# A change to a kernel

A Trainium2 kernel in raw Bass. Each change is traced through the code before it is run; then its result is given, and at the end why.

## The inputs

From the reference program:

~~~python
D_MODEL = 1024
BATCH = 1
SEQ = 512
DEPTH = 2
DEC_BATCH = 8
DEC_SEQ = 8
PAST_LEN = 2048
PAGE_SIZE = 128
N_EVEN = (DEPTH + 1) // 2
N_ODD = DEPTH // 2
RMS_EPS = 1e-6
D_A = D_MODEL // 2
POOL_WINDOWS = (2, 4, 8, 16)
POOL_GROUP = D_A // len(POOL_WINDOWS)
POOL_HIST = max(POOL_WINDOWS) - 1
H_B = 4
HD_B = 64
D_B = H_B * 2 * HD_B
Q_BLOCK = 128
D_C = D_MODEL // 2
CONV_W = 3
D_WINDOWS = ((128, 1), (512, 4), (2048, 16))
H_DG = 8
HD_D = 64
D_DG = H_DG * HD_D
D_FF = 4 * D_MODEL
D_IN_AB = D_A + 3 * D_B
D_IN_CD = 3 * D_C + 3 * len(D_WINDOWS) * D_DG
D_MIX_AB = D_A + D_B
D_MIX_CD = D_C + D_DG
kernel_name = "hybrid_pool_diffattn_shortconv_dilated_step"
_drawn_inputs = setup_inputs
def setup_inputs(seed: int = 0) -> dict:
    key = jax.random.key(seed)
    ks = jax.random.split(key, 24)
    f32 = jnp.float32
    n_pages = PAST_LEN // PAGE_SIZE
    n_pool = (DEC_BATCH * n_pages * 5) // 4
    def nrm(k, shape, scale=1.0):
        return jax.random.normal(k, shape, f32) * scale
    page_table = jax.random.permutation(ks[0], n_pool)[:DEC_BATCH * n_pages].reshape(DEC_BATCH, n_pages).astype(jnp.int32)
    d_bufs = [nrm(ks[1 + g], (N_ODD, DEC_BATCH, min(w, PAST_LEN), 2, H_DG, HD_D)) for g, (w, _) in enumerate(D_WINDOWS)]
    return {
        'x_prompt': nrm(ks[4], (BATCH, SEQ, D_MODEL)),
        'x_sample': nrm(ks[5], (DEC_BATCH, DEC_SEQ, D_MODEL)),
        'state_a_pool': nrm(ks[6], (N_EVEN, DEC_BATCH, POOL_HIST, D_A)),
        'cache_b_kv': nrm(ks[7], (N_EVEN, n_pool, PAGE_SIZE, 2, H_B, 2 * HD_B)),
        'state_c_conv': nrm(ks[8], (N_ODD, DEC_BATCH, CONV_W - 1, D_C)),
        'cache_d0_kv': d_bufs[0],
        'cache_d1_kv': d_bufs[1],
        'cache_d2_kv': d_bufs[2],
        'page_table': page_table,
        'norm_mix_g': 1.0 + nrm(ks[9], (DEPTH, D_MODEL), 0.05),
        'norm_mlp_g': 1.0 + nrm(ks[10], (DEPTH, D_MODEL), 0.05),
        'norm_out_g': 1.0 + nrm(ks[11], (D_MODEL,), 0.05),
        'w_in_ab': nrm(ks[12], (N_EVEN, D_MODEL, D_IN_AB), D_MODEL ** -0.5),
        'w_out_ab': nrm(ks[13], (N_EVEN, D_MIX_AB, D_MODEL), D_MIX_AB ** -0.5),
        'a_mix': nrm(ks[14], (N_EVEN, len(POOL_WINDOWS), POOL_GROUP, POOL_GROUP), POOL_GROUP ** -0.5),
        'a_scale': 1.0 + nrm(ks[15], (N_EVEN, D_A), 0.1),
        'b_lam': nrm(ks[16], (N_EVEN, 4, HD_B), 0.1),
        'b_subln_g': 1.0 + nrm(ks[17], (N_EVEN, 2 * HD_B), 0.05),
        'w_in_cd': nrm(ks[18], (N_ODD, D_MODEL, D_IN_CD), D_MODEL ** -0.5),
        'w_out_cd': nrm(ks[19], (N_ODD, D_MIX_CD, D_MODEL), D_MIX_CD ** -0.5),
        'c_conv_w': nrm(ks[20], (N_ODD, CONV_W, D_C), CONV_W ** -0.5),
        'w_up': nrm(ks[21], (DEPTH, D_MODEL, D_FF), D_MODEL ** -0.5),
        'w_down': nrm(ks[22], (DEPTH, D_FF, D_MODEL), D_FF ** -0.5),
    }
def setup_inputs(seed=0):
    import zlib
    import numpy as np
    out = dict(_drawn_inputs(seed))
    spreads = {}
    factors = {}
    for name, (base, spread) in spreads.items():
        noise = np.random.default_rng([zlib.crc32(name.encode()), seed]).standard_normal(out[name].shape)
        drawn = base * np.exp(spread * noise) if base else spread * noise
        out[name] = __import__('jax').numpy.asarray(drawn.astype(out[name].dtype))
    for name, factor in factors.items():
        out[name] = (out[name] * factor).astype(out[name].dtype)
    return out
~~~

## The kernel

This version passes the check below. Parts that the changes do not touch are left out, as marked.

~~~python
from contextlib import ExitStack, contextmanager
import numpy as np
import concourse.bass as bass
from concourse import mybir
F32 = mybir.dt.float32
F32R = mybir.dt.float32r
I32 = mybir.dt.int32
ALU = mybir.AluOpType
ACT = mybir.ActivationFunctionType
AX = mybir.AxisListType
ds = bass.ds
P = 128
D = 1024
KT_N = D // P
SEQ, NB, TS = 512, 8, 8
NS = NB * TS
# ... lines 17 to 23 left out
WIN, DIL = (128, 512, 2048), (1, 4, 16)
FF = 4 * D
T_AB, T_OA, T_M0 = 0, 16, 24
T_CD = T_M0 + 64
# ... lines 28 to 96 left out
def build(nc, a):
    with ExitStack() as ctx:
        sem = lambda name: ctx.enter_context(nc.semaphore(name))
        pp = [ctx.enter_context(nc.psum_tensor(f"pp{i}", [P, 1024], F32)) for i in range(4)]
        bank = [pp[i // 2][:, 512 * (i % 2):512 * (i % 2) + 512] for i in range(8)]
# ... lines 102 to 106 left out
        ctx.enter_context(nc.sbuf_tensor("whole_map", [P, total], F32))
        base = (base + 31) // 32 * 32
        def at(name, word, words, dt=F32):
            assert word + words <= total, (name, word + words, total)
            return nc.alloc_sbuf_tensor_at(name, [P, words], dt, offset=base + 4 * word)
        def tiles(t, n, first=0):
            return t[:, first * N:(first + n) * N].rearrange("p (k n) -> p k n", n=N)
        W_X, W_A, W_B = 0, KT_N * N, 3 * KT_N * N
# ... lines 115 to 146 left out
        W_BH, W_BL = W_B + 4 * N, W_B + KT_N * N + 4 * N
        W_V, W_K, W_Q, W_E = W_S, W_S + 2048, W_S + 3072, W_S + 6144
# ... lines 149 to 152 left out
        kring = [at("kring0", W_B, 2048), at("kring1", W_A + 2048, 2048)]
        vring = [at("vring0", W_B + KT_N * N, 2048), at("vring1", W_A + 6144, 2048)]
        kring_v, vring_v = ([t[:, :].rearrange("p (g f) -> p g f", g=4) for t in r] for r in (kring, vring))
        v_all = at("v_all", W_V, 2048)[:, :].rearrange("p (c f) -> p c f", c=4)
        k_tok = [at(f"k_tok{i}", W_K + 512 * i, 512) for i in range(2)]
# ... lines 158 to 160 left out
        v_s = qkv_s[:, :, 512:1024]
# ... lines 162 to 175 left out
        orun0 = at("orun0", W_TMP + N, 1024)
        pool_a = at("pool_a", W_Q + 1024, 2 * 528)[:, :].rearrange("p (i c) -> p i c", i=2)
        pool_s = at("pool_s", W_Q + 1024 + 1056, 2 * 184)[:, :].rearrange("p (i b c) -> p i b c", i=2, b=NB)
# ... lines 179 to 192 stand in the diff
        pt_s1, e_s1 = at("pt_s1", W_K, 512), at("e_s1", W_K + 512, 512)
        conv_tok, conv_rows = at("conv_tok", W_E, 512), at("conv_rows", W_E, 512)
        q_st1 = [q_st, at("q_st1", W_E + 512, 384)[:, :].rearrange("p (g i c) -> p g i c", g=3, i=4)]
# ... lines 196 to 213 left out
        s_const, s_x, s_gain, s_lam, s_hist, s_page = (sem(n) for n in
            ("const_loaded", "x_loaded", "gains_loaded", "lam_loaded", "hist_loaded", "pages_loaded"))
        raw_loaded = [sem(f"raw_loaded{i}") for i in range(2)]
        whi_ready, wlo_ready = sem("whi_ready"), sem("wlo_ready")
        tile_done, acc_free = sem("tile_done"), sem("acc_free")
        ahi_ready, a_ready = sem("ahi_ready"), sem("a_ready")
        bhi_ready, b_ready = sem("bhi_ready"), sem("b_ready")
        xsq_ready, sqs_done = sem("xsq_ready"), sem("sqs_done")
        ms_ready, v_ready, sqrt_ready = sem("ms_ready"), sem("v_ready"), sem("sqrt_ready")
        gain_ps, gain_ready, xt_ps, x_ready = sem("gain_ps"), sem("gain_ready"), sem("xt_ps"), sem("x_ready")
        sq_up = sem("sq_up")
        dve_step, pool_step = sem("dve_step"), sem("pool_step")
        lam_e, lam_d = sem("lam_e"), sem("lam_d")
# ... lines 227 to 232 stand in the diff
            ("hist_ps", "hist_done", "rows_ps", "rows_done", "rows_out"))
        pm_ready, mix_ps, mix_done = sem("pm_ready"), sem("mix_ps"), sem("mix_done")
        p0_s, p0_m, p0_e, p0_a, p0_t, p0_at, p0_pv, p0_o = (sem(f"p0_{n}") for n in
            ("s", "m", "e", "a", "t", "at", "pv", "o"))
        p1_s, p1_m, p1_e, p1_t, p1_pt, p1_pv, p1_o = (sem(f"p1_{n}") for n in
            ("s", "m", "e", "t", "pt", "pv", "o"))
        sub_sq, sub_ms, sub_v, sub_r, sub_d, sub_b, sub_t = (sem(f"sub_{n}") for n in
            ("sq", "ms", "v", "r", "d", "b", "t"))
        S0 = {n: sem(f"sa0_{n}") for n in
              ("k00", "k01", "k10", "k11", "v00", "v01", "v10", "v11", "q", "kt_ps", "kt_a", "kt_d", "s", "neg", "e",
               "pt_ps", "pt", "o_ps", "o", "fin", "fin_ps", "fin_d")}
        k1_loaded = [sem(f"k1_loaded{i}") for i in range(NK)]
        v1_loaded = [sem(f"v1_loaded{i}") for i in range(NV)]
        s1_q, s1_kt_ps, s1_kt_a, s1_kt_d, s1_s, s1_neg, s1_e, s1_pt_ps, s1_pt, s1_o_ps, s1_o, s1_fin, s1_fin_ps, s1_fin_d = (
            sem(f"s1_{n}") for n in ("q", "kt_ps", "kt_a", "kt_d", "s", "neg", "e", "pt_ps", "pt", "o_ps", "o", "fin",
                                     "fin_ps", "fin_d"))
        x_spilled, od_hi = sem("x_spilled"), sem("od_hi")
        cb_ps, cb_done, cb_low, cb_x, cb_e, cb_s, cb_c, cb_u = (sem(f"cb_{n}") for n in
            ("ps", "done", "low", "x", "e", "s", "c", "u"))
        y_ready, yt_ps, yt_done = sem("y_ready"), sem("yt_ps"), sem("yt_done")
        q_zero, rtok_ready = sem("q_zero"), sem("rtok_ready")
# ... lines 254 to 261 left out
        GO = (2, 1, 0)
        items1, duos1 = [], []
        for g in GO:
# ... lines 265 to 271 left out
        PAIRS1 = [range(0, duos1[3]), range(duos1[3], duos1[7]), range(duos1[7], duos1[11])]
# ... lines 273 to 300 left out
        def at_least(engine, semaphore, value):
            if not isinstance(value, int) or value > 0:
                engine.wait_ge(semaphore, value)
# ... lines 304 to 308 left out
        def load_block(eng, kv, b, i, half):
            slot, ring, done = i % 2, (kring_v, vring_v)[kv], S0[f"{'kv'[kv]}{i % 2}{half}"]
# ... lines 311 to 313 left out
            if kv == 0:
                at_least(eng, S0["kt_ps"], b * 16 + (4 * (i - 2) + p1))
            else:
                at_least(eng, S0["o_ps"], b * NB0 + (i - 1 if i >= 2 else i + 3 - NB0))
            for p in range(p0, p1):
                eng.dma_start(ring[slot][:, p, :],
                              a["cache_b_kv"][0][ds(page[p - p0], 1)].rearrange("o t v h e -> (o t) v (h e)")
                              [:, kv, :]).then_inc(done, 16)
        def loaded(b, i):
            return (2 * b + 1 + i // 2) * 32
        def load_page(eng, kv, j):
            g, b, cols = STEPS[PAGE_STEP[j]]
            s_ = cols[j - PAGE0[PAGE_STEP[j]]]
            src = a[f"cache_d{g}_kv"][0][b].rearrange("(i s) v h e -> i s v (h e)", s=DIL[g])[:, s_, kv, :]
            if kv == 0:
                if j >= NK:
                    eng.wait_ge(s1_kt_ps, j - NK + 1)
                eng.dma_start(kring1[j % NK][:, :], src).then_inc(k1_loaded[j % NK], 16)
            else:
                if j >= NV:
                    eng.wait_ge(s1_o_ps, PAGE_STEP[j - NV] + 1)
# ... lines 335 to 342 stand in the diff
            def unit(w, col, n, slot, wait=True):
                if wait:
# ... lines 345 to 347 left out
            def matrix(w, t0, n_tiles, first=0):
                if n_tiles // 4 - first == 1:
                    for s in range(2):
                        unit(w, 512 * first + 256 * s, t0 // 2 + 2 * first + s, s)
                    return
                with sp.Fori(first, n_tiles // 4) as i:
# ... lines 354 to 367 left out
            def cache_blocks():
# ... lines 369 to 372 left out
                            load_block(sp, 0, *after, half)
                for half in range(2):
# ... lines 375 to 381 stand in the diff
                        if not stored[n]:
# ... lines 383 to 389 stand in the diff
                            elif g == 0:
                                dst = v
                            elif g == 1:
                                dst = v.rearrange("(l r) f -> r l f", r=4)[c]
# ... lines 394 to 403 stand in the diff
                             a[n].rearrange("l (k p) -> (l k) p", p=P)).then_inc(s_gain, 16)
            sp.dma_start(gain_rows[32:40, :], a["norm_out_g"].rearrange("(k p) -> k p", p=P)).then_inc(s_gain, 16)
# ... lines 406 to 410 left out
            sp.dma_start(x_tok[0:NS, 4, :], a["x_sample"].rearrange("b t d -> (b t) d")).then_inc(s_x, 16)
# ... lines 412 to 421 left out
            matrix(w_ab, T_AB, 16, first=1)
# ... lines 423 to 426 left out
            sp.dma_start(a["new_pool_sample"][0][:, 7:15, :], e2[0][NS:P, :]).then_inc(rows_out, 16)
# ... lines 428 to 434 left out
            def cd_unit(n):
                if n < 18:
                    unit(w_cd, 1536 + 1536 * GO[n // 6] + 256 * (n % 6), T_CD // 2 + n, n % 2)
                elif n < 24:
                    unit(w_cd, (512, 1024, 0, 768, 1280, 256)[n - 18], T_CD // 2 + n, n % 2)
                else:
                    unit(w_oc, 256 * (n - 24), T_CD // 2 + n, n % 2)
# ... lines 442 to 445 left out
            sp.wait_ge(tile_done, T_CD)
            for j in range(NK):
                load_page(sp, 0, j)
            for j in range(NV):
# ... lines 450 to 456 left out
            for i in range(36):
                if i % 2 == 0:
                    cd_unit(8 + i // 2)
                if 3 <= i < N_ST + 3:
                    for j in range(PAGE0[i - 3] + NV, min(PAGE0[i - 2] + NV, PAGE0[N_ST])):
                        load_page(sp, 1, j)
                if i < N_ST:
                    for j in range(PAGE0[i] + NK, min(PAGE0[i + 1] + NK, PAGE0[N_ST])):
                        load_page(sp, 0, j)
                if i == 11:
                    store_tokens(2, a["new_d1_prompt"], a["new_d1_sample"], 1)
                if i == 23:
# ... lines 469 to 475 stand in the diff
            for j in range(2):
                sp.dma_start(a["new_conv_sample"][0][:, j, :], conv_rows[NS + 6 + j:P:8, :]).then_inc(rows_out, 16)
# ... lines 478 to 480 left out
            for t in range(5):
# ... lines 482 to 484 left out
                else:
                    sp.dma_start(a["y_sample"].rearrange("b t d -> (b t) d"), y_tok[0:NS, t, :]).then_inc(outs[2], 16)
            sp.wait_ge(outs[2], 80)
# ... lines 488 to 494 stand in the diff
                def four(G, first):
                    for q in range(4):
                        s = q % 2
                        pe.wait_ge(wlo_ready, G * 4 + (q + 1))
                        pe.wait_ge(acc_free, G * 4 + (q + 1))
                        for at_, k in enumerate(order):
                            if first and q == 0:
                                pe.wait_ge(ready, ready_base + (at_ + 1))
                            for n, (w, m) in enumerate(((whi_v, m_hi), (whi_v, m_lo), (wlo_v, m_hi))):
                                for h in range(2):
                                    last = pe.matmul(acc_h[s][:, h, :], w[s][:, k, :], m[:, k, NH * h:NH * h + NH],
                                                     start=(at_ == 0 and n == 0),
                                                     stop=(at_ == KT_N - 1 and n == 2))
                        last.then_inc(tile_done, 1)
                        if hook and first and q == 0:
# ... lines 510 to 533 left out
            def token_major(T, k_tiles, v_tiles, g):
                for c in range(5):
                    for kv, (ps, done) in enumerate(((tk_ps, tk_done), (tv_ps, tv_done))):
                        bk = bank[4 + c % 2 + 2 * kv]
                        if c >= 2:
                            pe.wait_ge(done, 5 * T + c - 1)
                        rows = P if c < 4 else NS
                        for i in range(4):
                            tile = (k_tiles, v_tiles)[kv][:, i, :]
                            src = proj_cols(tile[:, 0:SEQ], g, c) if c < 4 else tile[:, SEQ:N]
                            last = pe.transpose(bk[0:rows, P * i:P * i + P], src, ident)
                        last.then_inc(ps, 1)
            def sample_attention(other_work):
# ... lines 547 to 572 left out
                def values(b, i):
                    pe.wait_ge(S["pt"], b * NB0 + (i + 1))
                    at_least(pe, S["o"], b * NB0 + i)
                    parts = chunks(i)
# ... lines 577 to 611 left out
            for k in range(KT_N):
                if k >= 2:
                    pe.wait_ge(x_ready, k - 1)
                for t in range(5):
                    rows = P if t < 4 else NS
# ... lines 617 to 626 left out
            pe.wait_ge(acc_free, 2 + T_AB + 4)
# ... lines 628 to 631 left out
            pe.wait_ge(acc_free, 2 + T_AB + 16)
# ... lines 633 to 677 left out
            pe.wait_ge(tk_done, 5)
# ... lines 679 to 705 left out
            def tile(T, beside_k=None):
                s = T % 2
                pe.wait_ge(wlo_ready, T + 1)
                pe.wait_ge(acc_free, T + 1)
# ... lines 710 to 726 left out
            def group_scores(its, banks):
                g, c, _, heads, keys = items1[its[0]]
                w = P * len(keys)
                for j, t in enumerate(heads):
                    for it, bk in zip(its, banks):
                        r = 64 * items1[it][2]
                        k = pk[r:r + 64, 12 + t, 0:SEQ]
                        k = k[:, P * keys[0]:P * keys[0] + w] if g == 0 else proj_cols(k, g, c)
                        q = pk[r:r + 64, 4 * GO.index(g) + t, 0:SEQ]
                        ins = pe.matmul(bk[:, w * j:w * j + w], proj_cols(q, g, c), k, start=True, stop=True)
                        if t == heads[-1]:
                            ins.then_inc(p1_s, 1)
            def group_weights(it, bk):
                pe.wait_ge(p1_e, it + 1)
                for t in range(4):
                    last = pe.transpose(bk[:, P * t:P * t + P], e_p1[it % 4][:, P * t:P * t + P], ident)
                last.then_inc(p1_t, 1)
            def group_product(pair, bk):
                _, _, _, heads, keys = items1[2 * pair]
                pe.wait_ge(p1_pt, 2 * pair + 2)
                for j, t in enumerate(heads):
                    for k, kc in enumerate(keys):
                        for par in range(2):
                            at_, head = P * (len(keys) * j + k), 2 * t + par
                            last = pe.matmul(bk[64 * par:64 * par + 64, P * t:P * t + P],
                                             v_all[:, kc, 64 * head:64 * head + 64],
                                             pt_l1[(2 * pair + par) % 4][:, at_:at_ + P],
                                             start=(k == 0), stop=(k == len(keys) - 1))
# ... lines 755 to 761 stand in the diff
                    pe.wait_ge(s1_kt_a, KT_A[end])
                    pe.wait_ge(s1_kt_d, KT_D[end])
                    pe.wait_ge(s1_e, end - 1)
# ... lines 765 to 777 stand in the diff
                                pe.wait_ge(p1_pt, it - 1)
                            group_weights(it, bank[4 + it % 2])
                    if s >= 3:
# ... lines 781 to 787 stand in the diff
                        group_product(p, bank[6 + d % 2])
            def s_keys(i, p):
                j = PAGE0[i] + p
                on_dve = p % 2 == 1
                pe.wait_ge(k1_loaded[j % NK], 16 * (j // NK + 1))
                if i >= 24:
                    at_least(pe, s1_kt_a, KT_A[i])
                    pe.wait_ge(s1_o, i - 2)
                elif on_dve:
                    at_least(pe, s1_kt_d, KT_D[i] + p // 2)
                    at_least(pe, s1_o, i - 2)
                else:
                    at_least(pe, s1_kt_a, KT_A[i] + p // 2)
                bk = S1_KT[on_dve or i >= 24]
                for t in range(4):
                    last = pe.transpose(bk[:, P * t:P * t + P], kring1[j % NK][:, P * t:P * t + P], ident)
                last.then_inc(s1_kt_ps, 1)
            def s_scores(i):
# ... lines 806 to 809 left out
                at_least(pe, s1_kt_d, KT_D[i + 1])
                at_least(pe, s1_e, i)
                np_ = len(cols)
                for t in range(4):
                    last = pe.matmul(S1_SC[32 * t:32 * t + 32, 0:P * np_], q[:, g, t, :], kt1[:, t, 0:np_, :],
                                     start=True, stop=True)
                if i >= 24:
                    for g2 in range(3):
                        for t in range(4):
                            last = pe.matmul(S1_SC[32 * t:32 * t + 32, P + NS * g2:P + NS * g2 + NS], q[:, g2, t, :],
                                             k_s[:, g2, t, :], start=True, stop=True)
                last.then_inc(s1_s, 1)
            def s_weights(i):
                pe.wait_ge(s1_e, i + 1)
                at_least(pe, s1_pt, i)
                for n in range(4):
                    at_ = P * n if i < 24 or n == 0 else P + NS * (n - 1)
                    last = pe.transpose(S1_WT[:, P * n:P * n + P], e_s1[:, at_:at_ + P], ident)
                last.then_inc(s1_pt_ps, 1)
            def s_values(i):
# ... lines 830 to 835 left out
                for n in range(4):
                    if n < len(cols):
                        j, w = PAGE0[i] + n, P
                        pe.wait_ge(v1_loaded[j % NV], 16 * (j // NV + 1))
# ... lines 840 to 851 left out
            def z_rows(n):
                pe.wait_ge(acc_free, 2 + T_CD + 36 + (4, 10)[n])
# ... lines 854 to 896 left out
            def transpose_result(t):
                rows = P if t < 4 else NS
# ... lines 899 to 907 left out
            for t in range(5):
                rows = P if t < 4 else NS
# ... lines 910 to 913 left out
            pe.wait_ge(acc_free, 2 + T_END)
# ... lines 915 to 917 left out
        def _(dve):
# ... lines 919 to 952 left out
            def to_proj(group0=0):
                def evac(G, i, q):
                    dst = proj[:, ds(i * (4 * N) + (4 * group0 + q) * N, N)].rearrange("p (h c) -> p h c", h=2)
                    dve.tensor_tensor(dst, acc_h[q % 2], r_h, ALU.mult).then_inc(acc_free, 1)
                return evac
            def up(G, i, q):
                j = q % 2
                z = zbuf[:, N * j:N * j + N]
                dve.tensor_tensor(z.rearrange("p (h c) -> p h c", h=2), acc_h[j], r_h, ALU.mult).then_inc(acc_free, 1)
                dve.wait_ge(acc_free, G * 4 + (q + 3))
                dve.scalar_tensor_tensor(out=sqbuf[:, N * j:N * j + N], in0=z, scalar=0.0, in1=z, op0=ALU.max,
                                         op1=ALU.mult).then_inc(sq_up, 1)
            def up_post(b0):
                def post(G, i, q):
                    dve.wait_ge(bhi_ready, b0 + i * 4 + (q + 1))
                    at_ = ds(i * (4 * N) + q * N, N)
                    dve.tensor_tensor(b_lo[:, at_], sqbuf[:, N * (q % 2):N * (q % 2) + N], b_hi[:, at_].bitcast(F32),
                                      ALU.subtract).then_inc(b_ready, 1)
                return post
            def down(G, i, q):
                xt = x[:, ds(i * (4 * N) + q * N, N)].rearrange("p (h c) -> p h c", h=2)
                dve.tensor_tensor(xt, xt, acc_h[q % 2], ALU.add).then_inc(acc_free, 1)
# ... lines 975 to 982 left out
            def result_post(G, i, q):
                k = 4 * i + q
                dve.wait_ge(acc_free, 2 + T_M1 + 56 + k + 1)
                dve.tensor_scalar(y_feat[:, N * k:N * k + N], xk[:, k, :], gains[:, G_OUT + k:G_OUT + k + 1], None,
                                  ALU.mult).then_inc(y_ready, 1)
            def mlp(L, t0):
# ... lines 989 to 994 left out
                dense(lambda i: i + (G0 + 12), 2, up, up_post(24 + fb))
                if L == 0:
# ... lines 997 to 1004 stand in the diff
                    dst, rows = (v_all[:, c, :], P) if c < 4 else (v_s[0:NS, g, :], NS)
                    dve.tensor_copy(dst, bank[6 + c % 2][0:rows, :]).then_inc(tv_done, 1)
            def sample_attention(orun, stat, other_work):
# ... lines 1008 to 1016 left out
                def maximum(b, i):
                    dve.wait_ge(S["s"], b * NB0 + (i + 1))
                    sb, w = SCORES, 512 if i < 4 else NS
                    if i == 4:
                        sv = sb[:, 0:NS]
                        mv = cc("selfm").rearrange("p (g n) -> p g n", g=3)
                        link(dve.tensor_tensor(sv, sv, mv[:, 0, ds(b * (-8) + 56, NS)], ALU.add))
# ... lines 1024 to 1073 left out
            dve.tensor_scalar(dummy[:, :], cc("ones")[:, 0:1], 1.0, None, ALU.mult).then_inc(acc_free, 2)
# ... lines 1075 to 1099 left out
            dve.wait_ge(acc_free, 2 + T_AB + 16)
# ... lines 1101 to 1166 left out
            def evac_streams(q):
                L0 = NH // 16
                dst = dst_tile(0, q)
# ... lines 1170 to 1174 left out
                project(0, q, dst[:, SEQ:N], a1[:, SEQ - NH:NH], rnorm[:, SEQ:N]).then_inc(acc_free, 1)
            def halves_of(v):
                return v.rearrange("p (h c) -> p h c", h=2)
            def evac_conv(q):
                kind, k = conv_tile(q)
                c, z, y = vt[:, k % 2, :], vt[:, 2 + k % 2, :], pk[:, 12 + k, :]
                if kind == "c":
                    dve.tensor_tensor(halves_of(c), acc_h[q % 2], r_h, ALU.mult).then_inc(acc_free, 1)
                elif kind == "h":
                    dve.tensor_tensor(halves_of(z), acc_h[q % 2], halves_of(c), ALU.mult).then_inc(acc_free, 1)
                else:
                    dve.tensor_tensor(halves_of(y), acc_h[q % 2], halves_of(y), ALU.mult).then_inc(acc_free, 1)
            def gate(q):
                _, k = conv_tile(q)
                c = vt[:, k % 2, :]
                dve.wait_ge(acc_free, 2 + T_CD + 36 + q + 1)
                link(dve.tensor_tensor(c, c, rnorm[:, :], ALU.mult))
            def convolution(k):
# ... lines 1193 to 1195 left out
                dve.wait_ge(acc_free, 2 + T_CD + 36 + (3, 4, 9, 10)[k])
# ... lines 1197 to 1205 left out
            def group_maximum(it, bk):
                g, c, par, heads, keys = items1[it]
                dve.wait_ge(p1_s, it + 1)
                sv = bk.rearrange("p (h n) -> p h n", h=len(heads))
                name = "g2m" if g == 2 else "prev" if len(keys) == 2 else "causal"
                mask = con[:, C[name][0]:C[name][0] + P * len(keys)]
                link(dve.tensor_tensor(sv, sv, mask.unsqueeze(1).broadcast_to([P, len(heads), P * len(keys)]), ALU.add))
                h = 4 * par + heads[0]
                dve.tensor_reduce(neg1[:, g, c, h:h + len(heads)], sv, AX.X, ALU.max, negate=True).then_inc(p1_m, 1)
            def group_output(d, bk):
                dve.wait_ge(p1_pv, duos1[d])
                gi, c = d // 4, d % 4
                o = pk[:, 4 * gi:4 * gi + 4, 0:SEQ]
                dst = (o.rearrange("p i (l r) -> p r i l", r=4)[:, c, :, :] if GO[gi] == 1
# ... lines 1220 to 1231 stand in the diff
            neg_at = lambda i: neg_s[:, 8 * part1(i) + STEPS[i][1]:8 * part1(i) + STEPS[i][1] + 1]
            def s_keys(i, p):
                dve.wait_ge(s1_kt_ps, PAGE0[i] + p + 1)
                dve.tensor_copy(kt1[:, :, p, :], bank[7].rearrange("p (i n) -> p i n", i=4)).then_inc(s1_kt_d, 1)
            def s_maximum(i):
                g, b, _ = STEPS[i]
                j, w = part1(i), 512 if i < 24 else P + 3 * NS
# ... lines 1239 to 1245 left out
                else:
                    link(dve.tensor_tensor(S1_SC[:, 0:8], S1_SC[:, 0:8], cc("g0m"), ALU.add))
                    sv = S1_SC[:, P:w].rearrange("p (g n) -> p g n", n=NS)
                    mv = cc("selfm").rearrange("p (g n) -> p g n", g=3)
                    link(dve.tensor_tensor(sv, sv, mv[:, :, 56 - 8 * b:56 - 8 * b + NS], ALU.add))
# ... lines 1251 to 1270 left out
            def statistics(n, g):
                dve.wait_ge(cb_ps, 3 * n + g + 1)
                src, dst = bank[4][0:8, :].rearrange("p (c n) -> p c n", c=4), (nm, sm)[n][g][0:8, :]
# ... lines 1274 to 1310 left out
            def lo(k, src):
                dve.tensor_tensor(blk[:, k, :], src, bhk[:, k, :].bitcast(F32), ALU.subtract).then_inc(b_ready, 1)
# ... lines 1313 to 1324 left out
            def low_parts():
                for k in range(2):
                    dve.wait_ge(bhi_ready, 40 + k + 1)
                    lo(k, pk[:, 12 + k, :])
                dve.wait_ge(s1_fin_ps, 1)
                dve.tensor_copy(pk[:, 8:12, SEQ:N].rearrange("p i (b t) -> p i b t", b=NB),
# ... lines 1331 to 1338 stand in the diff
                                  ALU.subtract).then_inc(b_ready, 2)
                for t in range(2, 4):
# ... lines 1341 to 1369 left out
            for gi in range(4):
                for q in range(12):
                    T = T_CD + 12 * gi + q
                    if gi:
                        side(12 * (gi - 1) + q)
                    dve.wait_ge(tile_done, T + 1)
# ... lines 1376 to 1382 left out
                    elif gi < 3:
                        if q == 4:
                            dve.wait_ge(qs_saved, 2 + 2 * gi)
                        project(gi, q, halves_of(dst_tile(gi, q)), acc_h[q % 2], r_h).then_inc(acc_free, 1)
# ... lines 1387 to 1410 left out
        def _(act):
# ... lines 1412 to 1457 left out
            def mlp(L, t0):
# ... lines 1459 to 1462 left out
                    dense(lambda i: c * 4 + (i + G0), 2, up_post(c * 8 + 32 * L, fb))
                    dense(lambda i: c * 4 + (i + (G0 + 2)), 2)
# ... lines 1465 to 1478 stand in the diff
                def keys(b, i, pages):
                    for p in pages:
# ... lines 1481 to 1484 left out
                for b in range(NB):
                    for i in range(NB0):
                        keys_beside(b, i, keys, (0,))
                        neg, w = stat[:, S_NEG + i:S_NEG + i + 1], 512 if i < 4 else NS
                        act.wait_ge(S["neg"], b * NB0 + (i + 1))
                        at_least(act, S["pt_ps"], b * NB0 + i)
# ... lines 1491 to 1497 left out
                        n, rows = len(chunks(i)), P if i < 4 else NS
                        act.activation(pt_l0[i % 2][0:rows, 0:P * n], WEIGHTS[0:rows, 0:P * n],
# ... lines 1500 to 1555 left out
            dense(lambda i: i + T_OA // 4, 2, fin_post(1, G_MLP, acc_free, 2 + T_OA), static=True)
            mlp(0, T_M0)
            def group_exp(it, bk):
                g, c, par, heads, keys = items1[it]
                w = P * len(keys)
                act.wait_ge(p1_m, it + 1)
                if it >= 4:
                    act.wait_ge(p1_t, it - 3)
                for j, t in enumerate(heads):
                    h = 4 * par + t
                    last = act.activation(e_p1[it % 4][:, w * j:w * j + w], bk[:, w * j:w * j + w], ACT.Exp,
                                          bias=neg1[:, g, c, h:h + 1], accum_out=sum1[:, g, c, h:h + 1])
                last.then_inc(p1_e, 1)
            def group_weights(it, bk):
                act.wait_ge(p1_t, it + 1)
                if it >= 4:
# ... lines 1572 to 1584 stand in the diff
                act.wait_ge(s1_kt_ps, PAGE0[i] + p + 1)
                act.activation(kt1[:, :, p, :], bk.rearrange("p (i n) -> p i n", i=4), ACT.Copy).then_inc(s1_kt_a, 1)
            def s_exp(i):
                j, b, w = part1(i), STEPS[i][1], 512 if i < 24 else P + 3 * NS
                act.wait_ge(s1_neg, i + 1)
                at_least(act, s1_pt_ps, i)
                at_least(act, s1_o, i - 3)
# ... lines 1592 to 1596 left out
            def s_weights(i):
                act.wait_ge(s1_pt_ps, i + 1)
                at_least(act, s1_o_ps, i)
# ... lines 1600 to 1604 left out
            def hi(k, src):
                act.activation(bhk[:, k, :], src, ACT.Copy).then_inc(bhi_ready, 1)
            def high_parts():
                act.wait_ge(s1_o_ps, N_ST)
                act.wait_ge(acc_free, 2 + T_CD + 36 + 6)
# ... lines 1610 to 1614 left out
                act.wait_ge(acc_free, 2 + T_CD + 36 + 11)
# ... lines 1616 to 1631 left out
            for gi in range(4):
                for q in range(12):
                    T = T_CD + 12 * gi + q
                    if gi:
                        side(12 * (gi - 1) + q)
                    act.wait_ge(tile_done, T + 1)
# ... lines 1638 to 1644 left out
            act.wait_ge(acc_free, 2 + T_CD + 48)
# ... lines 1646 to 1651 left out
            for t in range(0, 5, 2):
                rows = P if t < 4 else NS
# ... lines 1654 to 1656 left out
                act.activation(y_tok[0:rows, t, :], y_ps[t][0:rows, :], ACT.Copy,
                               scale=r_tok[0:rows, t:t + 1]).then_inc(yt_done, 1)
        @block.gpsimd
        def _(pool):
# ... lines 1661 to 1664 left out
            def sum_squares(f):
                for k in range(KT_N):
                    pool.wait_ge(xsq_ready, 8 * f + k + 1)
                    src = zbuf[:, N * (k % 2):N * (k % 2) + N]
                    if k == 0:
                        if f:
                            pool.wait_ge(ms_ready, f)
                        pool.tensor_copy(sqsum[:, :], src).then_inc(sqs_done, 1)
                    else:
                        pool.wait_ge(sqs_done, 8 * f + k)
                        pool.tensor_tensor(sqsum[:, :], sqsum[:, :], src, ALU.add).then_inc(sqs_done, 1)
# ... lines 1676 to 1711 left out
            def copy(dst, src):
                pool.dma_start(dst, src).then_inc(outs[3], 16)
# ... lines 1714 to 1751 left out
            def piece(g, b, row, rows, cut):
                dst, src = kept(g)
# ... lines 1754 to 1762 left out
            pool.wait_ge(tile_done, T_CD)
            pool.memset(q_st1[1], 0.0).then_inc(q_zero, 1)
            pool.wait_ge(q_zero, 2)
            def save_group(gi):
                pool.wait_ge(acc_free, 2 + T_CD + 12 * gi + 8)
# ... lines 1768 to 1801 left out
            for b in range(0, NB, 4):
                pool.wait_ge(tile_done, T_M1 + 25 + b // 2)
                dst, src = kept(0)
# ... lines 1805 to 1829 left out
~~~

## The check

Each version is built for the chip and then run in the instruction-level simulator with its race detector on. The run must end, and the outputs must be finite and agree with the reference within bounds. A version can fail by a data race, a semaphore race, a deadlock, NaN or inf, wrong values, a read of memory that it has not written, or a refusal by the build. The simulator fills memory that was never written with NaN and refuses most reads of bytes that still belong to an earlier tile.

## Change 1, to the kernel above

~~~diff
--- before.py
+++ after.py
@@ -179,14 +179,14 @@
         hist_f = at("hist_f", W_Q + 1024 + 1056 + 368, 480)[:, :].rearrange("p (g b c) -> p g b c", g=4, b=NB)
         staged = [q_st[:, 0:1, :, :], q_st[:, 1:2, :, :]]
         kt_sa = [t[:, :].rearrange("p (i g n) -> p i g n", i=4, g=4) for t in kt_l0]
-        NK, NV = 5, 6
+        NK, NV = 5, 7
         kring1 = [at(f"kring1{i}", W_B + 512 * i, 512) for i in range(NK)]
         vring1 = [at(f"vring1{i}", W_B + 512 * (NK + i), 512) for i in range(NV)]
-        kt1 = at("kt1", W_B + 5632, 2048)[:, :].rearrange("p (i g n) -> p i g n", i=4, g=4)
+        kt1 = at("kt1", W_B + 6144, 2048)[:, :].rearrange("p (i g n) -> p i g n", i=4, g=4)
         orun1 = at("orun1", W_B + 8192, 1024)
         e_p1 = [at(f"e_p1{i}", W_X + 512 * i, 512) for i in range(4)]
         pt_l1 = [at(f"pt_l1{i}", W_X + 2048 + 512 * i, 512) for i in range(4)]
-        k_tok1 = [at("k_tok10", W_X + 4096, 512), at("k_tok11", W_B + 7680, 512)]
+        k_tok1 = pt_l1 + [at("k_tok14", W_X + 4096, 512)]
         nm = [at(f"nm{g}", W_X + 512 * g, 512) for g in range(3)]
         sm = [at(f"sm{g}", W_X + 1536 + 512 * g, 512) for g in range(3)]
         low = at("low", W_X + 3072, 512)[0:8, :]
@@ -227,6 +227,7 @@
         outs = [sem(f"outs{i}") for i in range(4)]
         tk_ps, tv_ps, tk_done, tv_done = (sem(n) for n in ("tk_ps", "tv_ps", "tk_done", "tv_done"))
         kout = [sem(f"kout{i}") for i in range(2)]
+        kout1 = [sem(f"kout1{c}") for c in range(5)]
         vout = sem("vout")
         q_scaled, qs_saved = sem("q_scaled"), sem("qs_saved")
         hist_ps, hist_done, rows_ps, rows_done, rows_out = (sem(n) for n in
@@ -335,8 +336,7 @@
                 eng.dma_start(vring1[j % NV][:, :], src).then_inc(v1_loaded[j % NV], 16)
         stored = [not (T == 3 and c < 3) for T in range(4) for c in range(5)]
         V_STORES = [sum(stored[0:5 * T + 5]) for T in range(4)]
-        K_BEFORE = [sum(stored[j] for j in range(n % 2, n, 2)) for n in range(22)]
-        K_STORES = (K_BEFORE[20], K_BEFORE[21])
+        K1_STORES = [[sum(stored[5 * t + c] for t in range(1, T + 1)) for c in range(5)] for T in range(4)]
         block = ctx.enter_context(nc.Block())
         @block.sync
         def _(sp):
@@ -375,7 +375,8 @@
                     load_block(sp, 0, 0, 1, half)
                 each_sequence(sp, sequence)
             def store_tokens(T, out_p, out_s, g):
-                k_buf = k_tok1 if T else k_tok
+                k_buf = k_tok1 if T else [k_tok[j % 2] for j in range(5)]
+                k_out = kout1 if T else [kout[j % 2] for j in range(5)]
                 for c in range(5):
                     n = 5 * T + c
                     for kv, done in ((0, tk_done), (1, tv_done)):
@@ -383,7 +384,7 @@
                             continue
                         sp.wait_ge(done, n + 1)
                         if c < 4:
-                            src = k_buf[n % 2][:, :] if kv == 0 else v_all[:, c, :]
+                            src = k_buf[c][:, :] if kv == 0 else v_all[:, c, :]
                             v = out_p[0, 0].rearrange("t v h e -> t v (h e)")[:, kv, :]
                             if T == 0:
                                 dst = v[P * c:P * c + P, :]
@@ -394,10 +395,10 @@
                             else:
                                 dst = v.rearrange("(l c r) f -> c r l f", c=4, r=4)[c]
                         else:
-                            src = k_buf[n % 2][0:NS, :] if kv == 0 else v_s[0:NS, g, :]
+                            src = k_buf[c][0:NS, :] if kv == 0 else v_s[0:NS, g, :]
                             v = out_s[0].rearrange("b t v h e -> b t v (h e)")
                             dst = v[:, v.shape[1] - TS:, kv, :]
-                        sp.dma_start(dst, src).then_inc(kout[n % 2] if kv == 0 else vout, 16)
+                        sp.dma_start(dst, src).then_inc(k_out[c] if kv == 0 else vout, 16)
             w_ab, w_oa = a["w_in_ab"][0], a["w_out_ab"][0]
             for m, n in enumerate(("norm_mix_g", "norm_mlp_g")):
                 sp.dma_start(gain_rows[16 * m:16 * m + 16, :],
@@ -469,7 +470,7 @@
                     store_tokens(3, a["new_d0_prompt"], a["new_d0_sample"], 0)
             sp.wait_ge(x_spilled, 16)
             sp.wait_ge(cb_ps, 19)
-            sp.wait_ge(kout[0], 16 * K_STORES[0])
+            sp.wait_ge(kout1[4], 16 * K1_STORES[3][4])
             sp.dma_start(x[:, :], a["x_spill"]).then_inc(x_spilled, 16)
             sp.wait_ge(cb_done, 20)
             sp.dma_start(a["new_conv_prompt"][0, 0], conv_rows[NS - 2:NS, :]).then_inc(rows_out, 16)
@@ -488,7 +489,9 @@
             sp.wait_ge(rows_out, 80)
             sp.wait_ge(vout, 16 * V_STORES[3])
             for i in range(2):
-                sp.wait_ge(kout[i], 16 * K_STORES[i])
+                sp.wait_ge(kout[i], 16 * (3 - i))
+            for c in range(5):
+                sp.wait_ge(kout1[c], 16 * K1_STORES[3][c])
         @block.tensor
         def _(pe):
             def dense(group, n_groups, m_hi, m_lo, ready, ready_base, hook=None, peel=False, order=range(KT_N)):
@@ -755,7 +758,17 @@
                 last.then_inc(p1_pv, 1)
             def prompt_attention(gi):
                 g, end = GO[gi], 12 * gi
+                first, n_pairs = PAIRS1[gi][0], len(PAIRS1[gi])
+                def pair_scores(s):
+                    p = first + s
+                    if p >= 2:
+                        pe.wait_ge(p1_e, 2 * p - 2)
+                    bk = 2 * (s % 2)
+                    group_scores((2 * p, 2 * p + 1), bank[bk:bk + 2])
+                pe.wait_ge(acc_free, 2 + T_CD + 12 * gi + 11)
+                pair_scores(0)
                 pe.wait_ge(acc_free, 2 + T_CD + 12 * (gi + 1))
+                pair_scores(1)
                 if gi == 0:
                     pe.wait_ge(hist_done, 2)
                 else:
@@ -765,13 +778,11 @@
                     pe.wait_ge(s1_pt, end - 2)
                     pe.wait_ge(s1_o, end - 3)
                 token_major(1 + gi, pk[:, 12:16, :], vt, g)
-                first, n_pairs = PAIRS1[gi][0], len(PAIRS1[gi])
-                for s in range(n_pairs + 3):
+                for s in range(2, n_pairs + 3):
                     if s < n_pairs:
-                        p = first + s
-                        if p >= 2:
-                            pe.wait_ge(p1_e, 2 * p - 2)
-                        group_scores((2 * p, 2 * p + 1), bank[2 * (p % 2):2 * (p % 2) + 2])
+                        pair_scores(s)
+                    if s == 2:
+                        pe.wait_ge(tk_done, 5 * (2 + gi))
                     if 2 <= s < n_pairs + 2:
                         for it in (2 * (first + s - 2), 2 * (first + s - 2) + 1):
                             if it >= 2:
@@ -781,7 +792,6 @@
                         p = first + s - 3
                         d = sum(p >= e for e in duos1)
                         if s == 3:
-                            pe.wait_ge(tk_done, 5 * (2 + gi))
                             pe.wait_ge(tv_done, 5 * (2 + gi))
                         if d >= 2:
                             pe.wait_ge(p1_o, d - 1)
@@ -997,8 +1007,8 @@
                     dense(lambda i: i + (G0 + 14), 2, down, fin_post(2, G_MIX + 8), static=True)
                 else:
                     dense(lambda i: i + (G0 + 14), 2, down, result_post, static=True, last=True)
-            def token_major(T, g):
-                for c in range(5):
+            def token_major(T, g, parts=range(5)):
+                for c in parts:
                     dve.wait_ge(tv_ps, 5 * T + c + 1)
                     if c == 0 and T:
                         dve.wait_ge(vout, 16 * V_STORES[T - 1])
@@ -1220,12 +1230,18 @@
                        else o[:, :, P * c:P * c + P])
                 dve.tensor_copy(dst, bk.rearrange("p (i n) -> p i n", i=4)).then_inc(p1_o, 1)
             def prompt_attention(gi):
-                dve.wait_ge(acc_free, 2 + T_CD + 12 * (gi + 1))
-                token_major(1 + gi, GO[gi])
                 first, n_pairs = PAIRS1[gi][0], len(PAIRS1[gi])
-                for s in range(n_pairs + 3):
+                at_ = lambda it: bank[(it - 2 * first) % 4]
+                group_maximum(2 * first, at_(2 * first))
+                group_maximum(2 * first + 1, at_(2 * first + 1))
+                token_major(1 + gi, GO[gi], (0, 1))
+                group_maximum(2 * first + 2, at_(2 * first + 2))
+                token_major(1 + gi, GO[gi], (2, 3))
+                group_maximum(2 * first + 3, at_(2 * first + 3))
+                token_major(1 + gi, GO[gi], (4,))
+                for s in range(2, n_pairs + 3):
                     for it in (2 * (first + s), 2 * (first + s) + 1) if s < n_pairs else ():
-                        group_maximum(it, bank[it % 4])
+                        group_maximum(it, at_(it))
                     if s >= 3 and first + s - 2 in duos1:
                         d = duos1.index(first + s - 2)
                         group_output(d, bank[6 + d % 2])
@@ -1331,8 +1347,6 @@
                                 bank[5][:, 0:256].rearrange("p (b i t) -> p i b t", b=NB, i=4)).then_inc(s1_fin_d, 1)
                 for t in range(2):
                     dve.wait_ge(bhi_ready, 42 + t + 1)
-                    if t == 0:
-                        dve.wait_ge(kout[1], 16 * K_STORES[1])
                     lo_prompt(t)
                 dve.wait_ge(od_hi, 1)
                 dve.tensor_tensor(blk[:, 4:8, SEQ:N], pk[:, 8:12, SEQ:N], bhk[:, 4:8, SEQ:N].bitcast(F32),
@@ -1465,14 +1479,15 @@
                 dense(lambda i: i + (G0 + 12), 2, up_post(24 + 32 * L, fb))
                 dense(lambda i: i + (G0 + 14), 2,
                       fin_post(2 + 2 * L, G_MIX + 8, acc_free, 2 + t0 + 56, hi=(L == 0)), static=True, last=(L == 1))
-            def token_major(T):
-                for c in range(5):
-                    n = 5 * T + c
-                    act.wait_ge(tk_ps, n + 1)
-                    if K_BEFORE[n]:
-                        act.wait_ge(kout[n % 2], 16 * K_BEFORE[n])
+            def token_major(T, parts=range(5)):
+                for c in parts:
+                    act.wait_ge(tk_ps, 5 * T + c + 1)
+                    if T == 0 and c >= 2:
+                        act.wait_ge(kout[c % 2], 16 * (c // 2))
+                    if T > 1 and c == 4:
+                        act.wait_ge(kout1[4], 16 * K1_STORES[T - 1][4])
                     rows = P if c < 4 else NS
-                    act.activation((k_tok1 if T else k_tok)[n % 2][0:rows, :], bank[4 + c % 2][0:rows, :],
+                    act.activation((k_tok1[c] if T else k_tok[c % 2])[0:rows, :], bank[4 + c % 2][0:rows, :],
                                    ACT.Copy).then_inc(tk_done, 1)
             def sample_attention(stat, other_work):
                 S = S0
@@ -1572,13 +1587,21 @@
                     act.wait_ge(p1_pv, it // 2 - 1)
                 act.activation(pt_l1[it % 4][:, :], bk[:, :], ACT.Copy).then_inc(p1_pt, 1)
             def prompt_attention(gi):
-                token_major(1 + gi)
                 first, n_pairs = PAIRS1[gi][0], len(PAIRS1[gi])
-                for s in range(n_pairs + 2):
-                    for it in (2 * (first + s - 2), 2 * (first + s - 2) + 1) if s >= 2 else ():
+                at_ = lambda it: bank[(it - 2 * first) % 4]
+                group_exp(2 * first, at_(2 * first))
+                group_exp(2 * first + 1, at_(2 * first + 1))
+                token_major(1 + gi, (0, 1))
+                group_exp(2 * first + 2, at_(2 * first + 2))
+                token_major(1 + gi, (2, 3, 4))
+                group_exp(2 * first + 3, at_(2 * first + 3))
+                for s in range(2, n_pairs + 2):
+                    for it in (2 * (first + s - 2), 2 * (first + s - 2) + 1):
+                        if it - 2 * first < 4:
+                            at_least(act, kout1[it % 4], 16 * K1_STORES[1 + gi][it % 4])
                         group_weights(it, bank[4 + it % 2])
                     for it in (2 * (first + s), 2 * (first + s) + 1) if s < n_pairs else ():
-                        group_exp(it, bank[it % 4])
+                        group_exp(it, at_(it))
             neg_at = lambda i: neg_s[:, 8 * part1(i) + STEPS[i][1]:8 * part1(i) + STEPS[i][1] + 1]
             def s_keys(i, p):
                 bk = S1_KT[i >= 24]
~~~

### Trace

1. The hunks in order.
- Layout: `NV` 6→7, `kt1` moves to `W_B + 6144`, `k_tok1` becomes `pt_l1` plus one buffer at `W_X + 4096`.
- New semaphores `kout1[0..4]`; `K1_STORES` replaces `K_BEFORE` and `K_STORES`.
- `store_tokens`: K source `k_buf[c]`, completion on `k_out[c]`.
- SP: the `x` reload waits on `kout1[4]`; final waits are rewritten.
- PE `prompt_attention`: two score pairs move ahead of `token_major`, banks go by `s % 2`, the `tk_done` wait moves to s == 2.
- DVE: `token_major` takes parts, interleaved with `group_maximum`; its `acc_free` wait and the `kout[1]` wait in `low_parts` go.
- ACT: `token_major` takes parts, interleaved with `group_exp`; a `kout1` wait precedes `group_weights`.

2. Does the layout overlap? `vring1` spans `W_B + 2560` to 2560 + 7·512 = 6144. `kt1` spans 6144 to 8192, where `orun1` starts. `k_tok11` at 7680 is gone. Nothing grows past 8192. Slot `j % NV` is computed from `NV` in both `load_page` and `s_values`. The removed DVE wait guarded `W_B + 7680`, which no store reads any more.

3. Counts. `stored` is false only for T = 3, c < 3. `K1_STORES[1]` = [1,1,1,1,1], `[2]` = [2,2,2,2,2], `[3]` = [2,2,2,3,3]. For T = 0, `kout[0]` takes c = 0, 2, 4 (48) and `kout[1]` takes c = 1, 3 (32), which matches `16 * (3 - i)`. ACT at T = 0 waits 16 for c = 2, 3 and 32 for c = 4, each being the store of chunk c − 2. All targets are reachable multiples of 16.

4. Do the early score matmuls hit a live accumulator? The definition of `acc_h` is left out. `pp` tiles hold 1024 columns, `acc_h[s]` has two halves, and `token_major` uses banks 4 to 7; the new waits fit `acc_h[0]` on banks 0–1 and `acc_h[1]` on banks 2–3. `acc_free` starts at 2 and the evacuation of tile T brings it to T + 3. `2 + T_CD + 12*gi + 11` is tile q = 10 evacuated, slot 0. `pair_scores(0)` writes banks 0–1 after it, and `pair_scores(1)` writes banks 2–3 after +12, tile q = 11. Bank `2*(s%2) + par` equals `(it - 2*first) % 4` on DVE and ACT. Pair 0 reads `pk` q and k slices; DVE waits `qs_saved` at q == 4, which fits K tiles at q 4..7, and `save_group` waits +8. Those evacuations lie below +11.

5. Bank reuse by `p1_e`. For s ≥ 2 the wait `2p - 2` covers the exps of pair p − 2, the previous users of the same banks. For s = 0, 1 the banks went through a full set of projection tiles since the previous group. One more question: the old code placed all scores after `pe.wait_ge(s1_e, end - 1)` and its companions. These guard the sample banks; `s_keys` on DVE reads `bank[7]` and `statistics` uses `bank[4]`. The definitions of `S1_SC` and `S1_WT` are left out, but sample work runs beside the projection tiles, which hold banks 0–3. The waits still precede `token_major`, the user of 4–7.

6. Is there a cycle in the interleave? PE order: pair 0, pair 1, then `token_major`. DVE: max 0, max 1, V copies c = 0, 1, max 2, copies 2, 3, max 3, copy 4. ACT: exp 0, exp 1, K copies 0, 1, exp 2, copies 2–4, exp 3. Both pairs are issued before PE blocks on `tk_done` or `tv_done`, so max 0–3 themselves wait on PE only through `p1_s`. PE at c = 2 needs copies c = 0; ACT reaches them after exp 1, which needs max 1, free. At c = 4 PE needs K copy 2, behind exp 2, behind max 2, behind DVE copies 0, 1, behind `vout` of T − 1, as before. PE's `s1_*` waits count up to `end - 1`, work that DVE and ACT place in `side` calls ahead of their `prompt_attention`. The chain resolves.

7. Does the new `kout1` wait block SP? `group_weights` for the first four items needs the K stores of this T for c = 0..3. SP issues stores for T = 2 at i == 11 and T = 3 at i == 23; the T = 1 call is left out. At i = 10 SP issues `cd_unit(13)`, whose slot wait is left out; unit 11 holds tiles 22, 23 of the second group, which precede `prompt_attention(1)`. Page loads through i = 11: V loads for step 8 onward offset `NV`, waiting `s1_o_ps` on step 8 + 1 = 9 = `end - 3`; K loads for step 11 wait `s1_kt_ps` up to `PAGE0[12]`. For T = 1 and 2 the old kernel already needed stores of c = 0..2 for ACT's copies c = 2..4 inside the same phase, so SP had to reach this point. Inside `store_tokens`, the K store c = 3 follows the V store c = 2, needing `tv_done`, which DVE gives without any `group_weights`.

8. `pt_l1` as K staging, write after PE read. ACT's copy into `pt_l1[c]` must follow the previous group's `group_product` reads. The copy waits `tk_ps`, raised on a transpose that PE issues after those products. The Trainium skill ("PSUM — Partial Sum Buffer") states that matmuls start and complete in program order, and a transpose is a matmul. For gi = 0, `e_p1` and `pt_l1` overlay `x`; the old K copy wrote `W_X + 4096` under the same `tk_ps`. Exp 0 now writes `e_p1[0]` without following PE's `hist_done` wait; it follows `acc_free` +11 of the layer's projection, and the `x_spilled` wait on ACT or PE is left out.

9. `pt_l1`, write after DMA read and write after write. `group_weights` items 0–3 of a group use `it % 4`, four distinct slots whatever `first` is, each waiting `kout1[it % 4]` at the count of this T. Later items follow on ACT. For T = 3, c < 3, no store reads the copy; ACT writes the slot twice. Between the two writes `group_weights` waits `p1_t`, which PE raises after `pe.wait_ge(tk_done, 5*(2+gi))` at s == 2, so the copy has completed. The next T's copy into `pt_l1[c]` comes after ACT's `kout1` waits. Buffer 4 has its own wait `K1_STORES[T-1][4]`.

10. Banks 4–5. Transposes of weights now always follow the `tk_done` wait. Products on banks 6–7 follow `tv_done` at s == 3; the loop from s = 2 still reaches it. The skipped trips s = 0, 1 held only scores.

11. The `x` reload overwrites `W_X`. It waits `kout1[4]` = 48 and `cb_ps`. Stores from `pt_l1[0..3]` were awaited by ACT, whose `p1_pt` PE awaits before the later `cb_ps` work. DVE's removed `acc_free` wait: `group_maximum` waits `p1_s`, raised after PE's `acc_free` wait for its banks, and V copies wait `tv_ps`, raised after both of PE's `acc_free` waits.

12. Weighing. No printed line yields a certain fault. The riskiest new access is ACT's overwrite of `pt_l1` while a K store reads it, closed by `at_least(act, kout1[it % 4], ...)`. A residual risk is a race on the earlier scores or exps through left-out lines. The forecast is a pass.

Verdict before the run: it passes the check (chance of passing: 73 in 100).

### Result

The version passed the check. It also gave the right result on a Trainium2 chip.

## Why change 1 passed

A near version failed with a data race:

~~~text
PsumBankConflict: PSUM bank conflict (core 0): PE WRITE(pp2) and the earlier Activation READ(pp2) both use PSUM bank 5, partitions 0-31, and nothing orders them: the earlier instruction is Activation instruction #448 and engine PE is only synchronized with Activation instructions through #447.
Prior Instruction I-16528 : ACT Activation wait:S[tk_ps]>=9 out=[dt.float32@pt_l13_124_set:[[512, 128], [1, 512]]] in=[dt.float32@pp2_set+512:[[1024, 128], [1, 512]], 0, 1, 0] func=ActivationFunctionType.Copy  update:S[tk_done]++1
[cut]
~~~

From that version to this one:

~~~diff
--- before.py
+++ after.py
@@ -782,4 +782,6 @@
                     if s < n_pairs:
                         pair_scores(s)
+                    if s == 2:
+                        pe.wait_ge(tk_done, 5 * (2 + gi))
                     if 2 <= s < n_pairs + 2:
                         for it in (2 * (first + s - 2), 2 * (first + s - 2) + 1):
@@ -791,5 +793,4 @@
                         d = sum(p >= e for e in duos1)
                         if s == 3:
-                            pe.wait_ge(tk_done, 5 * (2 + gi))
                             pe.wait_ge(tv_done, 5 * (2 + gi))
                         if d >= 2:
@@ -1593,7 +1594,6 @@
                 token_major(1 + gi, (0, 1))
                 group_exp(2 * first + 2, at_(2 * first + 2))
-                token_major(1 + gi, (2, 3))
+                token_major(1 + gi, (2, 3, 4))
                 group_exp(2 * first + 3, at_(2 * first + 3))
-                token_major(1 + gi, (4,))
                 for s in range(2, n_pairs + 2):
                     for it in (2 * (first + s - 2), 2 * (first + s - 2) + 1):
~~~

The weakest place is PSUM banks 4 and 5. ACT reads `bank[4 + c % 2]` in its K copies, and PE then writes the same banks in `group_weights(it, bank[4 + it % 2])`, first at s == 2.

The message names the K copy with `tk_ps>=9`, which is 5·1 + 3 + 1: T = 1, c = 3, bank 5, into `pt_l1[3]`. In the near version PE waited on `tk_done` only at s == 3. At s == 2 the transpose of item 1 into bank 5, the first PE write to that bank after the K transposes of c = 3 (chunk c = 4 uses banks 4 and 6, `pair_scores(2)` banks 0 and 1), waited on `p1_e` ≥ 2 alone. The wait inside `token_major` for c = 4, `5 * T + c - 1` = 8, covers copies through c = 2 only, which fits "only synchronized ... through #447".

This version puts `pe.wait_ge(tk_done, 5 * (2 + gi))` at s == 2, which is 10 for gi = 0 and covers all five copies. The other difference, ACT's copy c = 4 moved ahead of the fourth `group_exp`, does not order this pair, since `p1_e` ≥ 2 is raised before any of the copies. In the kernel before the change, ACT ran `token_major` ahead of every `group_exp`, so `p1_e` covered the copies.

The rule comes from the message, and the Trainium skill ("PSUM — Partial Sum Buffer") agrees: accesses of two engines to one bank and quadrant are to be guarded by a semaphore, since on the chip the two at once raise a collision error. The near version on a chip: not run.

The trace in hindsight. Step 10 decided it: the weight transposes on banks 4–5 follow the `tk_done` wait, the line the near version lacked at s == 2. Step 9 used the same wait for `pt_l1`.



Steps 4, 5, 7 and 8 rested on left-out lines: `acc_h`, the tile order of q and k, `S1_SC` and `S1_WT`, the slot wait in `unit`, the T = 1 store call and the `x_spilled` wait. The pass settles these doubts for the checked run: no race on the early scores or exps, no block on `kout1`.

To carry over. When a reorder moves an engine's PSUM evacuations behind the instruction whose semaphore PE waits on, list for the next PE write to that bank which count covers the last reader. A wait placed one loop trip after the first write to the bank does not order it.
